# A change to a kernel

A Trainium2 kernel in raw Bass. Each change is traced through the code before it is run; then its result is given, and at the end why.

## The inputs

From the reference program:

~~~python
D_MODEL = 1024
BATCH = 1
SEQ = 2048
DEPTH = 1
D_MIX = D_MODEL
D_CONV = D_MIX // 2
D_REC = D_MIX - D_CONV
CONV_WIDTH = 31
REC_EXPAND = 128
REC_HEADS = D_REC // REC_EXPAND
REC_DK = REC_EXPAND
REC_DV = D_REC // REC_HEADS
CHUNK = 64
D_IN = 2 * D_CONV + 4 * D_REC
IN_SPLITS = (D_CONV, 2 * D_CONV, 2 * D_CONV + D_REC, 2 * D_CONV + 2 * D_REC, 2 * D_CONV + 3 * D_REC)
N_GROUPS = 4
EXPERTS_PER_GROUP = 8
N_EXPERTS = N_GROUPS * EXPERTS_PER_GROUP
TOP_K = 2
D_EXPERT = D_MODEL // 4
EXPERT_BLOCK = 128
EPS = 1e-6
kernel_name = "hybrid_conv_hgrn2_hmoe_adaln"
_drawn_inputs = setup_inputs
def setup_inputs(seed: int = 0) -> dict:
    key = jax.random.key(seed)
    ks = jax.random.split(key, 24)
    nrm = jax.random.normal
    f32 = jnp.float32
    L, D = DEPTH, D_MODEL
    return {
        "x": nrm(ks[0], (BATCH, SEQ, D), f32),
        "c": nrm(ks[1], (BATCH, D), f32),
        "w_ada": nrm(ks[2], (L, D, 6 * D), f32) * (0.5 * D ** -0.5),
        "b_ada": nrm(ks[3], (L, 6 * D), f32) * 0.01,
        "g_pre_mix": 1.0 + 0.01 * nrm(ks[4], (L, D), f32),
        "g_post_mix": 1.0 + 0.01 * nrm(ks[5], (L, D), f32),
        "w_in": nrm(ks[6], (L, D, D_IN), f32) * D ** -0.5,
        "dw_kernel": nrm(ks[7], (L, CONV_WIDTH, D_CONV), f32) * CONV_WIDTH ** -0.5,
        "dw_bias": nrm(ks[8], (L, D_CONV), f32) * 0.01,
        "conv_ln_gain": 1.0 + 0.01 * nrm(ks[9], (L, D_CONV), f32),
        "conv_ln_bias": nrm(ks[10], (L, D_CONV), f32) * 0.01,
        "lb_logits": nrm(ks[11], (L + 1, D_REC), f32) * 0.1,
        "rec_norm_gain": 1.0 + 0.01 * nrm(ks[12], (L, REC_DV), f32),
        "w_out": nrm(ks[13], (L, D_MIX, D), f32) * D_MIX ** -0.5,
        "g_pre_ffn": 1.0 + 0.01 * nrm(ks[14], (L, D), f32),
        "g_post_ffn": 1.0 + 0.01 * nrm(ks[15], (L, D), f32),
        "w_router_group": nrm(ks[16], (L, D, N_GROUPS), f32) * D ** -0.5,
        "b_router_group": nrm(ks[17], (L, N_GROUPS), f32) * 0.01,
        "w_router_expert": nrm(ks[18], (L, D, N_EXPERTS), f32) * D ** -0.5,
        "b_router_expert": nrm(ks[19], (L, N_EXPERTS), f32) * 0.01,
        "w_gate": nrm(ks[20], (L, N_EXPERTS, D, D_EXPERT), f32) * D ** -0.5,
        "w_up": nrm(ks[21], (L, N_EXPERTS, D, D_EXPERT), f32) * D ** -0.5,
        "w_down": nrm(ks[22], (L, N_EXPERTS, D_EXPERT, D), f32) * D_EXPERT ** -0.5,
    }
def setup_inputs(seed=0):
    import zlib
    import numpy as np
    out = dict(_drawn_inputs(seed))
    spreads = {}
    factors = {'g_post_mix': 3.306,
     'dw_bias': 2.996,
     'conv_ln_gain': 3.862,
     'conv_ln_bias': 3.623,
     'lb_logits': 3.434,
     'rec_norm_gain': 3.389,
     'g_post_ffn': 8.0,
     'b_router_expert': 2.958}
    for name, (base, spread) in spreads.items():
        noise = np.random.default_rng([zlib.crc32(name.encode()), seed]).standard_normal(out[name].shape)
        drawn = base * np.exp(spread * noise) if base else spread * noise
        out[name] = __import__('jax').numpy.asarray(drawn.astype(out[name].dtype))
    for name, factor in factors.items():
        out[name] = (out[name] * factor).astype(out[name].dtype)
    return out
~~~

## The kernel

This version passes the check below. Parts that the changes do not touch are left out, as marked.

~~~python
import concourse.bass as bass
from concourse import mybir
from contextlib import ExitStack
F32 = mybir.dt.float32
F32R = mybir.dt.float32r
I32 = mybir.dt.int32
U32 = mybir.dt.uint32
BF16 = mybir.dt.bfloat16
ALU = mybir.AluOpType
ACT = mybir.ActivationFunctionType
AX = mybir.AxisListType
P = 128
D = 1024
KD = D // P
SEQ = 2048
DC = 512
NCH = DC // P
NH = 4
CW = 31
HALO = CW - 1
T = 512
NB = SEQ // T
NT = T // P
CH = 64
NTILES = SEQ // P
NG, NEG = 4, 8
NE = NG * NEG
FE = 256
NR = NG + NE
# ... lines 30 to 49 left out
class Chain:
    def __init__(self, eng, sem, base=0):
        self.eng, self.sem, self.base, self.n = eng, sem, base, 0
    def step(self, ins):
        ins.then_inc(self.sem, 1)
        self.n += 1
# ... lines 56 to 60 left out
def mixer_phase(nc, ap, c):
    with ExitStack() as ctx:
        sb = lambda n, s, d=F32: ctx.enter_context(nc.sbuf_tensor(n, s, d))
        def sem(n):
            c.mixer_sems.append(ctx.enter_context(nc.semaphore(n)))
            return c.mixer_sems[-1]
# ... lines 67 to 72 left out
        NSLOT = 3
        win, win_rest = overlaid("win", [P, NSLOT, 2 * D])
        tiles, win_high = overlaid("tiles", [P, NSLOT, 2 * D])
        piece_view = lambda w: w.rearrange("p (k n) -> p k n", k=KD)
        xt = win[:, 2].rearrange("p (a n) -> p a n", a=2)
        yt = tiles[:, 1].rearrange("p (a n) -> p a n", a=2)
# ... lines 79 to 90 left out
        qd, ki, ke = by_head(0), by_head(1), by_head(2)
# ... lines 92 to 96 left out
        sums = sb("sums", [P, 48])
        early = c.logits[:].rearrange("p t n -> p (t n)")
        cond = c.cols[:, VEC["c"][0]:VEC["c"][1]]
        mod, lbt = early[:, KD:7 * KD], early[:, 7 * KD:7 * KD + 4 * NCH].rearrange("p (a n) -> p a n", a=4)
        bank = [ctx.enter_context(nc.psum_tensor(f"bank{i}", [P, 512], F32)) for i in range(4)]
        pS = ctx.enter_context(nc.psum_tensor("pS", [P, 512], F32))
        pO = ctx.enter_context(nc.psum_tensor("pO", [P, 512], F32))
        bank += [pS, pO]
        pD = ctx.enter_context(nc.psum_tensor("pD", [P, 512], F32))
        pT = ctx.enter_context(nc.psum_tensor("pT", [P, 512], F32))
        vec_in, mask_step, turned, cols_ready, cond_ready = (
            sem(n) for n in ("vec_in", "mask_step", "turned", "cols_ready", "cond_ready"))
        lb_in = sem("lb_in")
        ada_in = [sem(f"ada_in{i}") for i in range(4)] + [sem(f"ada_late_in{i}") for i in range(3)]
        route_in, act_passed = sem("route_in"), sem("act_passed")
        ada_used, ada_summed, ada_cols_done, scale1_ready, mod_ready = (
            sem(n) for n in ("ada_used", "ada_summed", "ada_cols_done", "scale1_ready", "mod_ready"))
        GROUP = P // 4
        cond_wide = early[:, 8 * NR:8 * NR + KD * GROUP].rearrange("p (k n) -> p k n", k=KD)
        EARLY_VECS, SPLIT_VEC = ("c", "b_ada", "g_pre_mix"), VEC["g_pre_mix"][1]
        ROW_ORDER = (0, 1, 2, 3, 6, 7, 8, 9)
        rows_done = lambda p: (ada_used, 4 * (ROW_ORDER.index(p) + 1))
        mod_step, diag_ready, row_done, bias_ready = (
            sem(n) for n in ("mod_step", "diag_ready", "row_done", "bias_ready"))
        x_in = [sem(f"x_in{i}") for i in range(NT)]
# ... lines 122 to 135 left out
        rT_ready, rin_ready, logit_ready, logit_saved = sem("rT_ready"), sem("rin_ready"), sem("logit_ready"), sem("logit_saved")
# ... lines 137 to 139 left out
        score_ready, masked, keT_psum, keT_ready = sem("score_ready"), sem("masked"), sem("keT_psum"), sem("keT_ready")
        dstate_ready, state_ready, o_ready, o_saved = sem("dstate_ready"), sem("state_ready"), sem("o_ready"), sem("o_saved")
        o_squared, o_ms, o_rstd, o_gated = sem("o_squared"), sem("o_ms"), sem("o_rstd"), sem("o_gated")
        oT_psum, yT_rec, yT_conv = sem("oT_psum"), sem("yT_rec"), sem("yT_conv")
        a_norm, a_out, a_ln = (sem(n) for n in ("a_norm", "a_out", "a_ln"))
# ... lines 145 to 150 stand in the diff
        w_d = ap["w_in"][0].rearrange("(k p) n -> p k n", p=P)
        NPIECE = 12
        GATE, Q, FG, VI, GG = DC, 2 * DC, 3 * DC, 4 * DC, 5 * DC
        PIECES = [((j * P, P), (GATE + j * P, P)) for j in range(NCH)]
        PIECES += [((Q + j * P, P), (FG + j * P, P)) for j in range(NH)]
# ... lines 156 to 188 left out
        tile_no = lambda t, w: t * NT - 2 + w
        def present(kind, at, t):
            if kind in TILE_WORK:
                return at[0] >= (2 if t == 0 else 0) and (t < NB or at[0] < 2)
            if kind in NEXT_WORK:
                return t < NB - 1
            if kind in FIRST_WORK:
                return t == 0
# ... lines 197 to 203 stand in the diff
        def bank_of(unit, t):
            kind, i, half = unit
# ... lines 206 to 211 stand in the diff
            if kind == "T":
                return hT_raw[half], (t + 1) * NT + i + 1
            if kind == "y":
                return y_normed, 2 * tile_no(t, i) + half + 1
            if kind == "r":
                return rin_ready, 2 * tile_no(t, i) + half + 1
            if kind == "l":
                return logit_saved, tile_no(t, i) + 1
# ... lines 220 to 228 left out
        def _(sp):
# ... lines 230 to 234 left out
            def load_piece(t, j):
# ... lines 236 to 238 left out
                at = 0
                for a, n in PIECES[j]:
                    sp.dma_start(piece_view(win[:, j % NSLOT])[:, :, at:at + n], w_d[:, :, a:a + n]).then_inc(win_in[j % NSLOT], 16)
# ... lines 242 to 258 left out
            sp.wait_ge(proj_ready, NB * AU)
# ... lines 260 to 266 left out
        def _(pool):
            def load_residual(t, w):
                pool.dma_start(xres[:, w % 2], x_d[tile_no(t, w) * P:tile_no(t, w) * P + P, :]).then_inc(res_in[w % 2], 16)
# ... lines 270 to 272 left out
            def store(t, ws):
                if t < NB:
                    pool.wait_ge(proj_ready, (t + 1) * AU)
                else:
                    pool.wait_ge(rT_ready, 2 * tile_no(t, 0))
                    for s in xn_stored:
                        pool.wait_ge(s, 8 * tile_no(t, 0))
                for w in ws[:2]:
                    load_residual(t, w)
                for w in ws:
                    g = tile_no(t, w)
                    rows = slice(g * P, (g + 1) * P)
                    pool.wait_ge(x1_ready, g + 1)
                    pool.dma_start(x1_d[rows, :], yt[:, w % 2]).then_inc(x1_stored[w % 2], 16)
                    pool.wait_ge(xn_ready, g + 1)
                    pool.dma_start(xn_d[rows, :], xres[:, w % 2]).then_inc(xn_stored[w % 2], 16)
# ... lines 289 to 320 left out
            pool.dma_start(c.brow[0:1, NG:NR], ap["b_router_expert"]).then_inc(route_in, 16)
# ... lines 322 to 329 left out
            for s in x1_stored + xn_stored:
                pool.wait_ge(s, NB * 32)
            pool.wait_ge(y_cleared, (NTILES + 1) * 16)
        @block.tensor
        def _(pe):
# ... lines 335 to 369 left out
            def ada_columns(m):
# ... lines 371 to 374 left out
                if m == 5:
                    pe.wait_ge(masked, NB * NT)
# ... lines 377 to 391 left out
            def piece_half(t, n):
                j, half = n // 2, n % 2
                high, rest = piece_view(win_high[:, j % NSLOT]), piece_view(win_rest[:, j % NSLOT])
# ... lines 395 to 404 left out
                else:
                    for s in range(2):
                        tok = slice((2 * half + s) * P, (2 * half + s + 1) * P)
# ... lines 408 to 413 left out
            def first_quarter(n, s):
# ... lines 415 to 417 left out
                high, rest = piece_view(win_high[:, 0]), piece_view(win_rest[:, 0])
                cols, tok = slice(n * P, (n + 1) * P), slice(s * 256, (s + 1) * 256)
# ... lines 420 to 432 left out
            def y_half(t, w, half):
                if half == 0:
                    pe.wait_ge(wo_in, 16)
                    pe.wait_ge(yT_rec, tile_no(t, w) + 1)
                    pe.wait_ge(yT_conv, tile_no(t, w) + 1)
# ... lines 438 to 442 left out
            def router_turn(t, i):
                pe.wait_ge(xn_ready, tile_no(t, i) + 1)
                for half in range(2):
                    out = take("r", i, half, t)
                    for j in range(4):
                        k = half * 4 + j
                        last = nc.tensor.transpose(out[:, j * P:(j + 1) * P], xres[:, i % 2, k * P:(k + 1) * P], c.ident[:])
                    last.then_inc(rT_ready, 1)
# ... lines 451 to 458 stand in the diff
                wait(pe, masked, t * NT)
                for k in range(NCH):
                    last = nc.tensor.matmul(pS[:], c.ones[:], cv[:, k, :], start=(k == 0), stop=(k == NCH - 1))
                last.then_inc(mean_ready, 1)
            def variance(t):
# ... lines 464 to 468 left out
            def scores(t, i):
                tok = slice(i * P, (i + 1) * P)
                if i == 0:
                    pe.wait_ge(exp_used, (t + 1) * 3 * NH)
                    pe.wait_ge(centred, (t + 1) * NCH)
                    if t == 0:
                        pe.wait_ge(mod_ready, 1)
                    wait(pe, yT_rec, t * NT)
# ... lines 477 to 484 stand in the diff
                    last = nc.tensor.transpose(pT[:, h * P:(h + 1) * P], ke[:, h, tok], c.ident[:])
                last.then_inc(keT_psum, 1)
            def state_sums(t, i):
# ... lines 488 to 492 left out
                for h in range(NH):
                    at = (i % 2) * 512 + h * P
# ... lines 495 to 500 left out
            def outputs(t, i):
# ... lines 502 to 511 left out
                at = i * P
# ... lines 513 to 529 left out
            def gain_rows():
# ... lines 531 to 535 left out
                for k in range(KD):
                    last = nc.tensor.matmul(bank[2][0:1, 0:NR], c.shift2[:, k:k + 1], c.wroute[:, k, :],
# ... lines 538 to 541 left out
            def bias_rows():
                pe.wait_ge(*taken[3])
                pe.wait_ge(bias_ready, 1)
                nc.tensor.matmul(bank[3][:, 0:NR], c.ones[0:1, :], c.brow[0:1, :], start=True, stop=True).then_inc(row_done, 1)
                taken[3] = mod_ready, 3
# ... lines 547 to 562 stand in the diff
                for kind, *at in FIRST if t == 0 else TAIL if t == NB else FINAL if t == NB - 1 else MIDDLE:
                    if not present(kind, at, t):
                        continue
                    if kind == "T":
                        turn_in(t + 1, *at)
                    elif kind == "piece":
                        piece_half(t + 1, *at)
                    elif kind in FIRST_WORK:
                        {"ada": ada_half, "columns": middle_columns, "rows": gain_rows, "bias": bias_rows}[kind](*at)
# ... lines 572 to 578 stand in the diff
            nc.tensor.transpose(pS[:, 0:SPLIT_VEC], tmp[0:SPLIT_VEC, 0:P], c.ident[0:SPLIT_VEC, 0:SPLIT_VEC]).then_inc(turned, 1)
            for i in range(2):
                turn_in(0, i)
# ... lines 582 to 592 left out
            last.then_inc(turned, 1)
# ... lines 594 to 608 left out
        def _(act):
# ... lines 610 to 626 left out
            def high_input(t, i):
                tok = slice(i * P, (i + 1) * P)
                for half in range(2):
                    act.wait_ge(hT_raw[half], t * NT + i + 1)
                A(hT_high[:, :, tok], hT[:, :, tok], ACT.Copy).then_inc(hT_split, 1)
            def split_piece(t, j):
                act.wait_ge(win_in[j % NSLOT], win_bytes(t, j))
                if j == 1 and t > 0:
                    act.wait_ge(logit_ready, tile_no(t - 1, 3) + 1)
# ... lines 636 to 642 left out
                A(win_high[:, j % NSLOT], win[:, j % NSLOT], ACT.Copy).then_inc(high_ready, 1)
            def gates(t):
# ... lines 645 to 650 left out
                for h in range(NH):
# ... lines 652 to 657 left out
                    A(qd[:, h], bank[n % 4][:], ACT.Copy).then_inc(q_parts, 1)
                    act.wait_ge(proj_ready, t * AU + n + 2)
                    A(ki[:, h], bank[(n + 1) % 4][:], ACT.Sigmoid).then_inc(q_parts, 1)
                    split_piece(t, NCH + h + 2)
                for h in range(NH):
                    n = t * NH + h
                    act.wait_ge(q_parts, 3 * n + 3)
                    A(ki[:, h], ki[:, h], ACT.Identity, scale=c.oneless[:, h:h + 1], bias=c.lb[:, h:h + 1]).then_inc(forget_ready, 1)
                    act.wait_ge(forget_ready, n + 1)
                    act.wait_ge(q_gated, n + 1)
                    A(ke[:, h], ki[:, h], ACT.Identity, scale=-1.0, bias=c.ones[:, 0:1]).then_inc(ke_ready, 1)
                for j in range(2):
                    for half in range(2):
# ... lines 671 to 673 left out
                        A(v[:, 2 * half:2 * half + 2, j * 256:(j + 1) * 256], src, ACT.Copy).then_inc(v_ready, 1)
# ... lines 675 to 686 left out
            def save_row(rows, p, columns, parts=(0, 1)):
                act.wait_ge(*rows_done(p))
                wait(act, ada_cols_done, columns)
                for r in parts:
                    A(c.grow[:, r * 512:(r + 1) * 512], rows[r][:], ACT.Copy).then_inc(row_saved, 1)
            def log_forget(t, h):
                act.wait_ge(ke_ready, t * NH + h + 1)
                A(ki[:, h], ki[:, h], ACT.Ln).then_inc(logf_ready, 1)
            def head_exps(t, h):
# ... lines 696 to 699 left out
                A(scr[:, 0:T], ki[:, h], ACT.Exp).then_inc(exp_ready, 1)
                A(decay[:, h], ki[:, h, CH - 1::CH], ACT.Exp).then_inc(exp_ready, 1)
                A(scr[:, T:2 * T], ki[:, h], ACT.Exp, scale=-1.0).then_inc(exp_ready, 1)
            def end_exp(t, h):
                act.wait_ge(diff_ready, t * NH + h + 1)
                A(tmp[:], tmp[:], ACT.Exp).then_inc(end_ready, 1)
            def y_sums(t, w):
                g = tile_no(t, w)
                ch = Chain(act, a_out, 7 * g)
                if w < 2:
                    act.wait_ge(proj_ready, min(t + 1, NB) * AU)
# ... lines 711 to 713 left out
                wait(act, logit_ready, g - 1)
# ... lines 715 to 721 left out
            def x1_sums(t, w):
# ... lines 723 to 726 left out
                for half in range(2):
                    cols = slice(half * 512, (half + 1) * 512)
                    ch.link(A(xres[:, w % 2, cols], yt[:, w % 2, cols], ACT.Square, accum_out=sums[:, 16 + half:17 + half]))
# ... lines 730 to 733 left out
            def router_in(t, w):
                g = tile_no(t, w)
                act.wait_ge(x1_stored[w % 2], t * 32 + 16 * (w // 2))
# ... lines 737 to 742 stand in the diff
            def variance(t):
                act.wait_ge(var_ready, t + 1)
                A(sq[:, 0, :], pO[:], ACT.Ln, bias=c.epsc[:], scale=1.0 / DC).then_inc(a_ln, 1)
# ... lines 746 to 752 left out
            def save_keys(t, i):
# ... lines 754 to 756 left out
                A(scr[:, (i % 2) * 512:(i % 2 + 1) * 512], pT[:], ACT.Copy).then_inc(keT_ready, 1)
            def square_outputs(t, i):
# ... lines 759 to 767 left out
            def save_turned(t, i):
                act.wait_ge(oT_psum, t * NT + i + 1)
                wait(act, y_ready, 2 * (t * NT + i) - 2)
                A(yT[:, i % 2, NH:, :], (pT, pD)[i % 2][:].rearrange("p (h n) -> p h n", h=NH), ACT.Copy,
                  scale=col("rec_norm_gain", 0)).then_inc(yT_rec, 1)
            FIRST = [("ln", 0), ("ln", 1), ("ln", 2), ("end", 0), ("exps", 0), ("xsum", 0), ("ln", 3), ("sq", 0), ("exps", 1),
                     ("end", 1), ("xsum", 1), ("exps", 2), ("end", 2), ("sq", 1), ("raw", 0), ("row",), ("end", 3),
                     ("sq", 2), ("exps", 3), ("sq", 3), ("split", 0), ("xsum", 2), ("high", 0), ("key", 0), ("var",),
# ... lines 776 to 795 stand in the diff
            def steps(t):
                for kind, *at in FIRST if t == 0 else TAIL if t == NB else FINAL if t == NB - 1 else MIDDLE:
                    if not present(kind, at, t):
                        continue
                    if kind in NEXT_WORK:
                        {"xsum": x_sums, "raw": raw_input, "high": high_input, "split": split_piece}[kind](t + 1, *at)
                    elif kind in FIRST_WORK:
# ... lines 803 to 809 stand in the diff
            act.wait_ge(cols_ready, 1)
            A(cond_wide[:, 0:KD, 0:1], cond.unsqueeze(2), ACT.Silu)
            A(cond, cond, ACT.Silu).then_inc(cond_ready, 1)
# ... lines 813 to 833 left out
        def _(dve):
# ... lines 835 to 838 left out
            def ada_sums(m, halves=(0, 1)):
                if m in (2, 5):
                    dve.wait_ge(proj_ready, AU if m == 2 else NB * AU)
                for half in halves:
                    p = 2 * m + half
                    dve.wait_ge(*ada_load(p))
                    for k in range(4):
# ... lines 846 to 848 left out
                        else:
                            mod_chain.sync()
                            ins = V.scalar_tensor_tensor(out=ada_acc[m], in0=w, scalar=factor, in1=ada_acc[m],
# ... lines 852 to 863 left out
            def rest_of_input(t, i):
                dve.wait_ge(hT_split, t * NT + i + 1)
                tok = slice(i * P, (i + 1) * P)
# ... lines 867 to 871 left out
            def conv(t):
# ... lines 873 to 877 left out
                def taps(pair, w0, w1):
                    for w in range(w0, w1):
                        for j in pair:
# ... lines 881 to 886 left out
                            else:
                                dve.wait_ge(conv_step, done[j])
                                ins = V.scalar_tensor_tensor(out=cv[:, j], in0=u[:, j, w:w + T], scalar=tap, in1=cv[:, j],
# ... lines 890 to 928 left out
            def head_gates(t):
                for h in range(NH):
                    dve.wait_ge(q_parts, (t * NH + h) * 3 + 2)
                    V.tensor_tensor(qd[:, h], qd[:, h], ke[:, h], ALU.mult).then_inc(q_gated, 1)
            def scan(t, h):
                dve.wait_ge(logf_ready, t * NH + h + 1)
                V.tensor_tensor_scan(ki[:, h], c.restart[:], ki[:, h], 0.0, ALU.mult, ALU.add).then_inc(b_ready, 1)
            def to_end(t, h):
# ... lines 937 to 941 left out
                V.tensor_tensor(tmp[:].rearrange("p (n k) -> p n k", k=CH),
                                b3[:, :, CH - 1:CH].to_broadcast([P, T // CH, CH]), b3, ALU.subtract).then_inc(diff_ready, 1)
            def decayed(t, h):
# ... lines 945 to 947 left out
                V.tensor_tensor(qd[:, h], qd[:, h], scr[:, 0:T], ALU.mult).then_inc(exp_used, 1)
                dve.wait_ge(exp_ready, 3 * n + 3)
                dve.wait_ge(diff_ready, n + 1)
                V.tensor_tensor(ki[:, h], ke[:, h], scr[:, T:2 * T], ALU.mult).then_inc(exp_used, 1)
# ... lines 952 to 954 left out
            def y_norm(t, w):
# ... lines 956 to 965 left out
                V.tensor_tensor(yt[:, w % 2], yt[:, w % 2], xres[:, w % 2], ALU.add).then_inc(x1_ready, 1)
            def x1_norm(t, w):
                dve.wait_ge(x1_rstd, 2 * tile_no(t, w) + 2)
                V.tensor_scalar(xres[:, w % 2], yt[:, w % 2], sums[:, 14 + w % 2:15 + w % 2], None, ALU.mult).then_inc(xn_ready, 1)
            def save_logits(t, w):
                g = tile_no(t, w)
                dve.wait_ge(logit_ready, g + 1)
                V.tensor_tensor(c.logits[:, g, :],
                                place("l", w, 0, t)[:, 0:NR], c.brow[:], ALU.add).then_inc(logit_saved, 1)
            def centre(t):
                dve.wait_ge(mean_ready, t + 1)
                for k in range(NCH):
                    V.scalar_tensor_tensor(out=cv[:, k], in0=pS[:], scalar=-1.0 / DC, in1=cv[:, k],
# ... lines 979 to 983 left out
            def place_conv(t, i):
                wait(dve, y_ready, 2 * (t * NT + i) - 2)
                if i == 0:
# ... lines 987 to 993 stand in the diff
            def next_state(t, i, s):
                m = 2 * i + s
                dve.wait_ge(dstate_ready, t * 2 * NT + 2 * i + 2)
# ... lines 997 to 999 left out
                for h in range(NH):
                    hc = slice(h * P, (h + 1) * P)
                    last = V.scalar_tensor_tensor(out=c.state[:, 1 - s, hc], in0=c.state[:, s, hc],
# ... lines 1003 to 1013 left out
            def output_squares(t, i):
                dve.wait_ge(o_squared, t * NT + i + 1)
                V.tensor_reduce(sums[:, 32 + 4 * i:36 + 4 * i], tmp[:].rearrange("p (h n) -> p h n", h=NH), axis=AX.X, op=ALU.add).then_inc(o_ms, 1)
            def gate_outputs(t, i):
                dve.wait_ge(o_rstd, t * NT + i + 1)
                dve.wait_ge(g_parts, (t + 1) * 4)
                for h in range(NH):
                    hc = slice(h * P, (h + 1) * P)
# ... lines 1022 to 1024 left out
            FIRST = [("scan", 0), ("scan", 1), ("diff", 0), ("centre",), ("head", 0), ("diff", 1), ("xnorm", 0), ("scan", 2),
                     ("head", 1), ("diff", 2), ("scan", 3), ("xnorm", 1), ("head", 2), ("diff", 3), ("ada", 0),
                     ("raw", 0), ("head", 3), ("ada", 1), ("state", 0, 0), ("mask", 0), ("raw", 1), ("xnorm", 2),
                     ("state", 0, 1), ("scale",), ("osave", 0), ("mask", 1), ("raw", 2), ("xnorm", 3), ("oms", 0),
                     ("state", 1, 0), ("mods",), ("state", 1, 1), ("osave", 1), ("gateo", 0), ("raw", 3), ("oms", 1),
# ... lines 1030 to 1036 stand in the diff
                     ("diff", 2), ("raw", 3), ("scan", 3), ("head", 2), ("diff", 3), ("scale",), ("head", 3),
                     ("ynorm", 0), ("mask", 0), ("state", 0, 0), ("place", 0), ("x1norm", 0), ("state", 0, 1),
                     ("ynorm", 1), ("mask", 1), ("osave", 0), ("state", 1, 0), ("oms", 0), ("gateo", 0),
                     ("state", 1, 1), ("logit", 0), ("osave", 1), ("x1norm", 1), ("mask", 2), ("state", 2, 0),
# ... lines 1041 to 1047 stand in the diff
                     ("ynorm", 0), ("mask", 0), ("state", 0, 0), ("place", 0), ("x1norm", 0), ("state", 0, 1),
                     ("ynorm", 1), ("mask", 1), ("osave", 0), ("state", 1, 0), ("oms", 0), ("gateo", 0),
                     ("state", 1, 1), ("logit", 0), ("osave", 1), ("x1norm", 1), ("mask", 2), ("state", 2, 0),
                     ("place", 1), ("oms", 1), ("gateo", 1), ("logit", 1), ("state", 2, 1), ("ynorm", 2), ("osave", 2),
                     ("x1norm", 2), ("mask", 3), ("oms", 2), ("gateo", 2), ("place", 2), ("state", 3, 0), ("ynorm", 3),
                     ("osave", 3), ("logit", 2), ("x1norm", 3), ("oms", 3), ("state", 3, 1), ("gateo", 3),
                     ("logit", 3), ("place", 3), ("late", 1)]
            TAIL = [("group",), ("ynorm", 0), ("x1norm", 0), ("expert",), ("ynorm", 1), ("x1norm", 1), ("last",), ("logit", 0), ("logit", 1)]
            def steps(t):
                for kind, *at in FIRST if t == 0 else TAIL if t == NB else FINAL if t == NB - 1 else MIDDLE:
# ... lines 1058 to 1073 left out
            def modulation():
# ... lines 1075 to 1078 left out
                mod_chain.step(V.scalar_tensor_tensor(out=c.scale2[:], in0=m_of(4), scalar=1.0, in1=cols("g_pre_ffn"),
                                                      op0=ALU.add, op1=ALU.mult))
                mod_chain.step(V.tensor_copy(c.shift2[:], m_of(3)))
                mod_chain.link(V.tensor_tensor(c.gcol[:, 0:KD], m_of(2), cols("g_post_mix"), ALU.mult))
                for r in range(2):
                    for j in range(4):
                        k = 4 * r + j
                        last = V.tensor_scalar(diag[r][:, j * P:(j + 1) * P], c.ident[:], c.gcol[:, k:k + 1], None, ALU.mult)
                    last.then_inc(diag_ready, 1)
            def gains():
                for r in range(2):
                    dve.wait_ge(row_done, r + 1)
                    mod_chain.step(V.tensor_copy(c.grow[:, r * 512:(r + 1) * 512], bank[r][:]))
                dve.wait_ge(row_done, 3)
                V.tensor_tensor(c.brow[0:1, :], c.brow[0:1, :], bank[2][0:1, 0:NR], ALU.add).then_inc(bias_ready, 1)
                for k in range(KD):
                    mod_chain.step(V.tensor_scalar(c.wroute[:, k, :], c.wroute[:, k, :], c.scale2[:, k:k + 1], None, ALU.mult))
                mod_chain.sync()
                dve.sem_inc(mod_ready, 1)
            def bias_to_rows():
                dve.wait_ge(row_done, 4)
                mod_chain.link(V.tensor_copy(c.brow[:], bank[3][:, 0:NR]))
                dve.sem_inc(mod_ready, 1)
            def first_groups():
                dve.wait_ge(ln_normed, NB * NCH)
                dve.wait_ge(logit_saved, NTILES - 2)
# ... lines 1105 to 1114 left out
            dve.wait_ge(turned, 1)
# ... lines 1116 to 1124 left out
            dve.wait_ge(turned, 2)
# ... lines 1126 to 1164 left out
    V, n = nc.vector, rows.stop - rows.start
# ... lines 1166 to 1173 left out
    V, n = nc.vector, rows.stop - rows.start
    link(V.scalar_tensor_tensor(out=c.e8[0][:, rows], in0=c.e8[2][:, rows], scalar=-1e30, in1=c.e8[0][:, rows], op0=ALU.mult, op1=ALU.add))
# ... lines 1176 to 1181 left out
    V, tiles = nc.vector, rows.stop - rows.start
    best, index, diff, cand, onehot = best[:, rows], c.t16[1][:, rows], diff[:, rows], cand[:, rows], onehot[:, rows]
    wide = lambda a: a.unsqueeze(2).to_broadcast([P, tiles, n])
    link(V.tensor_reduce(best, values, axis=AX.X, op=ALU.max))
# ... lines 1186 to 1188 left out
    link(V.tensor_reduce(index, cand, axis=AX.X, op=ALU.min))
    link(V.tensor_tensor(onehot, cand, wide(index), ALU.is_equal))
EARLY_ROWS = 8
EARLY, LATE = slice(0, NTILES - 2), slice(NTILES - 2, NTILES)
def routing_stage(nc, ap, c):
    with ExitStack() as ctx:
        sb = lambda n, s, d=F32: ctx.enter_context(nc.sbuf_tensor(n, s, d))
        sem = c.sem
        psum = lambda n: ctx.enter_context(nc.psum_tensor(n, [P, 512], F32))
        NA = 2 * NTILES
        GROUP, NEAR = 8, 20
        lane, blk, turn_of = sb("lane", [P, P], BF16), sb("blk", [P, TAB], BF16), sb("turn_of", [P, NA], BF16)
        here, after, beyond = sb("here", [P, 1]), sb("after", [P, 1]), sb("beyond", [P, 1])
# ... lines 1202 to 1254 left out
    def route_scalar(act):
        A = nc.scalar.activation
# ... lines 1257 to 1263 left out
        A(one16[:], c.ones[:], ACT.Copy).then_inc(route_act_step, 1)
# ... lines 1265 to 1270 left out
        def place(q):
            part = slice(GROUP * q, GROUP * q + GROUP)
            act.wait_ge(equal_ready, q + 1)
            A(at_blk[:, part, 0], at_blk[:, part, 0], ACT.Copy, scale=here[:]).then_inc(table_ready, 1)
# ... lines 1275 to 1289 left out
        A(c.weight_turned[:], pw[0:NA, 0:P], ACT.Copy).then_inc(weight_saved, 1)
        act.wait_ge(weight_saved, 1)
        act.dma_start(ap["weight"].rearrange("(t p) a -> t (p a)", p=P), c.weight_turned[:]).then_inc(c.weight_stored, 16)
    def route_tensor(pe):
# ... lines 1294 to 1300 left out
        nc.tensor.matmul(pc[:, 0:NE], one16[:], cum[:, :, NTILES - 1], start=True, stop=True).then_inc(rank_ready, 1)
        nc.tensor.matmul(pr[:], behind[:], flat(hot[:]), start=True, stop=False)
        nc.tensor.matmul(pr[:], one16[:], flat(cum[:]), start=False, stop=True).then_inc(rank_ready, 1)
        for first, past, tables, rows in ((0, 8, 1, 2), (8, 16, 2, 3), (NEAR, 24, 4, 3), (16, NEAR, 4, 4), (24, NA, 5, 4)):
            pe.wait_ge(table_ready, tables)
            pe.wait_ge(row_ready, rows)
# ... lines 1307 to 1313 left out
        nc.tensor.transpose(pw[0:NA, 0:P], weight[:].rearrange("p k t -> p (k t)"), c.ident[:]).then_inc(weight_psum, 1)
    def route_vector(dve):
        V = nc.vector
# ... lines 1317 to 1375 left out
        L(V.scalar_tensor_tensor(out=spare[:], in0=total[:], scalar=2.0, in1=block_end[:, NE - 1:NE], op0=ALU.mult, op1=ALU.subtract))
# ... lines 1377 to 1383 left out
        V.scalar_tensor_tensor(out=upto[1][:], in0=rank[:], scalar=after[:], in1=counted[:], op0=ALU.is_le, op1=ALU.mult)
        L(V.scalar_tensor_tensor(out=upto[2][:], in0=block_end[:], scalar=here[:], in1=listed[:], op0=ALU.is_le, op1=ALU.mult))
# ... lines 1386 to 1394 left out
        L(V.scalar_tensor_tensor(out=col[:, 2:3], in0=third[:], scalar=float(-NE * WSLOTS), in1=col[:, 2:3], op0=ALU.mult, op1=ALU.add))
        at = 0
# ... lines 1397 to 1410 left out
def load_residual(eng, ap, c, parts):
    for n in parts:
        if 2 * n < EARLY_ROWS:
            rows = c.x1_early[:, 2 * n:2 * n + 2]
        elif n < NTILES // 2 - 1:
            rows = c.x1_all[:, 2 * n - EARLY_ROWS:2 * n - EARLY_ROWS + 2]
        else:
            rows = c.late_rows[:, 0:2 * D].rearrange("p (t n) -> p t n", t=2)
        eng.dma_start(rows, ap["x1"][2 * n * P:(2 * n + 2) * P, :]
                      .rearrange("(t p) n -> p t n", p=P)).then_inc(c.x1_in, 16)
def fetch_rows(nc, pool, ap, c, b, s, n):
    nc.gpsimd.tensor_copy(c.rows[:, s:s + 1], c.block_token[:, bass.ds(b, 1)]).then_inc(c.row_copied, 1)
# ... lines 1423 to 1431 left out
def expert_stage(nc, ap, c):
    sb = c.kept_tensor
    sem = c.sem
# ... lines 1435 to 1452 left out
    py = [psum("py0"), psum("py1")]
# ... lines 1454 to 1466 left out
        both = eng.value_load(c.block_rank[0:1, bass.ds(b, 1)], min_val=0, max_val=NE * WSLOTS - 1)
# ... lines 1468 to 1616 left out
    def expert_scalar(act):
        A = nc.scalar.activation
        def round_weights(b, slot, q):
            if not (isinstance(b, int) and b == 0):
                act.wait_ge(quarter_done, 4 * b - 3 + q)
            A(w_high[:, QK * q:QK * q + QK, :], c.wgu[:, bass.ds(slot, 1), QK * q:QK * q + QK, :].rearrange("p a k n -> p (a k) n"),
              ACT.Copy).then_inc(w_high_ready, 1)
# ... lines 1624 to 1630 left out
        def round_input(b, half):
            act.wait_ge((x_raw_act, x_raw_dve)[half], b + 1)
            A(x_high[:, 4 * half:4 * half + 4, :], x_raw[:, 4 * half:4 * half + 4, :], ACT.Copy).then_inc(x_high_ready, 1)
# ... lines 1634 to 1638 left out
        def save(b, s, half, times):
# ... lines 1640 to 1643 left out
            A(yb[:, s, half * 512:(half + 1) * 512], py[half][:], ACT.Copy, scale=c.row_weight[:, s:s + 1]).then_inc(y_saved, 1)
# ... lines 1645 to 1686 left out
        V = nc.vector
# ... lines 1688 to 1748 left out
def combine_stage(nc, ap, c, out):
    sem = c.sem
# ... lines 1751 to 1760 left out
    y_in = [sem(f"y_in{i}") for i in range(NTILES)]
    out_stored, squared, logged, rstd_ready, gated, out_ready = (
        sem(n) for n in ("out_stored", "squared2", "logged", "rstd_ready", "gated", "out_ready"))
# ... lines 1764 to 1768 left out
    def combine_sync(sp):
# ... lines 1770 to 1783 left out
        sp.wait_ge(out_stored, NTILES * 16)
    def combine_scalar(act):
        A = nc.scalar.activation
        act.preload_act_table_set("natural_log_exp_and_others")
        def save(i):
            n = ON_PE.index(i)
            for half in range(2):
                act.wait_ge(summed, 2 * n + half + 1)
                A(c.x1_of(i)[:, half * 512:(half + 1) * 512], c.pairs[n % 3][half][:], ACT.Copy).then_inc(sum_saved, 1)
        for g, group in enumerate(GROUPS):
# ... lines 1794 to 1801 left out
            for i in group:
                if i in ON_PE:
# ... lines 1804 to 1807 left out
                    A(rstd_diag(n), c.ident[:], ACT.Copy, scale=rstd[:, i:i + 1]).then_inc(diag_made, 1)
# ... lines 1809 to 1835 left out
        V = nc.vector
# ... lines 1837 to 1865 left out
        c.ident, c.ones, c.causal = (sb(n, [P, P]) for n in ("ident", "ones", "causal"))
# ... lines 1867 to 1871 left out
        c.logits = sb("logits", [P, NTILES, NR])
# ... lines 1873 to 1906 left out
        c.sem = lambda n: ctx.enter_context(nc.semaphore(n))
# ... lines 1908 to 1967 left out
~~~

## The check

Each version is built for the chip and then run in the instruction-level simulator with its race detector on. The run must end, and the outputs must be finite and agree with the reference within bounds. A version can fail by a data race, a semaphore race, a deadlock, NaN or inf, wrong values, a read of memory that it has not written, or a refusal by the build. The simulator fills memory that was never written with NaN and refuses most reads of bytes that still belong to an earlier tile.

## Change 1, to the kernel above

~~~diff
--- before.py
+++ after.py
@@ -145,6 +145,7 @@
         conv_step, q_gated, ke_ready, y_normed, diff_ready = (
             sem(n) for n in ("conv_step", "q_gated", "ke_ready", "y_normed", "diff_ready"))
         row_saved, col_read, vec_late_in = sem("row_saved"), sem("col_read"), sem("vec_late_in")
+        logit_rows, logit_rows_saved = sem("logit_rows"), sem("logit_rows_saved")
         CONV_STEPS, MASK_STEPS = NCH * CW + 2 * NCH, 12
         block = ctx.enter_context(nc.Block())
         x_d, x1_d, xn_d = ap["x"][0], ap["x1"], ap["xn"]
@@ -197,7 +198,7 @@
             if kind in LAST_WORK:
                 return t == NB - (kind == "late")
             return t < NB
-        TILE_WORK = ("y", "r", "l", "ysum", "x1sum", "rin", "ynorm", "x1norm", "logit")
+        TILE_WORK = ("y", "r", "l", "lt", "lsave", "ysum", "x1sum", "rin", "ynorm", "x1norm", "logit")
         NEXT_WORK = ("T", "piece", "xsum", "raw", "high", "split", "xnorm", "input", "rest")
         FIRST_WORK = ("ada", "columns", "rows", "bias", "mods", "gains", "row", "bcopy")
         LAST_WORK = ("late", "last", "group", "expert")
@@ -206,6 +207,8 @@
             if kind == "T":
                 return 2 * (1 if i == 3 else i) + half if t < 0 else 2 + half
             return i % 4 if kind == "A" else 2 * (i % 2) + half
+        across = lambda t, w: t < NB - 1 or t == NB - 1 and w < 2
+        across_before = lambda t, w: max(0, tile_no(t, w))
         place = lambda kind, i, half, t: bank[bank_of((kind, i, half), t)]
         def reader(unit, t):
             kind, i, half = unit
@@ -451,8 +454,23 @@
             def logits(t, i):
                 pe.wait_ge(rin_ready, 2 * tile_no(t, i) + 2)
                 out = take("l", i, 0, t)
+                if across(t, i):
+                    for k in range(KD):
+                        at = k % 2 * CH
+                        last = nc.tensor.matmul(out[at:at + NR, 0:P], c.wroute[:, k, :], yt[:, i % 2, k * P:(k + 1) * P],
+                                                start=k < 2, stop=k >= KD - 2, skip_group_check=True)
+                        if k >= KD - 2:
+                            last.then_inc(logit_rows, 1)
+                    return
                 for k in range(KD):
                     last = nc.tensor.matmul(out[:, 0:NR], yt[:, i % 2, k * P:(k + 1) * P], c.wroute[:, k, :], start=(k == 0), stop=(k == KD - 1))
+                last.then_inc(logit_ready, 1)
+            def turn_logits(t, i):
+                pe.wait_ge(logit_rows_saved, across_before(t, i) + 1)
+                out = place("l", i, 0, t)
+                for g in range(2):
+                    rows = slice(g * CH, g * CH + NR)
+                    last = nc.tensor.matmul(out[:, 0:NR], yt[rows, i % 2, 0:P], c.ident[rows, rows], start=(g == 0), stop=(g == 1))
                 last.then_inc(logit_ready, 1)
             def mean(t):
                 pe.wait_ge(conv_step, (t + 1) * CONV_STEPS)
@@ -477,8 +495,12 @@
                 else:
                     pe.wait_ge(masked, t * NT + i)
                 for h in range(NH):
-                    last = nc.tensor.matmul(pS[:, h * P:(h + 1) * P], ki[:, h, tok], qd[:, h, tok], start=True, stop=True)
-                last.then_inc(score_ready, 1)
+                    for s in range(2):
+                        a, b = i * P + s * CH, h * P + s * CH
+                        last = nc.tensor.matmul(pS[s * CH:(s + 1) * CH, b:b + CH], ki[:, h, a:a + CH], qd[:, h, a:a + CH],
+                                                start=True, stop=True, skip_group_check=True)
+                        if h == NH - 1:
+                            last.then_inc(score_ready, 1)
                 if i > 0:
                     pe.wait_ge(state_ready, t * 2 * NT + 2 * i)
                 for h in range(NH):
@@ -547,16 +569,16 @@
             FIRST = [("mean",), ("ada", 0), ("ada", 1), ("T", 0), ("var",), ("A", 0), ("T", 1), ("B", 0), ("O", 0), ("T", 2),
                      ("A", 1), ("columns",), ("B", 1), ("T", 3), ("O", 1), ("A", 2), ("oT", 0), ("B", 2), ("rows",),
                      ("O", 2), ("oT", 1), ("y", 2, 0), ("y", 2, 1), ("bias",), ("A", 3), ("y", 3, 0), ("y", 3, 1),
-                     ("B", 3), ("r", 2), ("O", 3), ("l", 2), ("piece", 0), ("r", 3), ("oT", 2), ("oT", 3), ("l", 3),
+                     ("B", 3), ("r", 2), ("O", 3), ("l", 2), ("r", 3), ("lt", 2), ("piece", 0), ("oT", 2), ("l", 3), ("oT", 3), ("lt", 3),
                      ("piece", 1)]
             MIDDLE = [("y", 0, 0), ("T", 0), ("mean",), ("T", 1), ("y", 0, 1), ("T", 2), ("var",), ("T", 3), ("y", 1, 0),
                      ("y", 1, 1), ("A", 0), ("B", 0), ("O", 0), ("r", 0), ("A", 1), ("B", 1), ("l", 0), ("O", 1),
-                     ("A", 2), ("oT", 0), ("r", 1), ("B", 2), ("l", 1), ("y", 2, 0), ("oT", 1), ("O", 2), ("y", 2, 1),
-                     ("y", 3, 0), ("A", 3), ("y", 3, 1), ("B", 3), ("r", 2), ("O", 3), ("l", 2), ("piece", 0),
-                     ("r", 3), ("oT", 2), ("oT", 3), ("l", 3), ("piece", 1)]
+                     ("A", 2), ("lt", 0), ("oT", 0), ("r", 1), ("B", 2), ("l", 1), ("y", 2, 0), ("oT", 1), ("lt", 1), ("O", 2), ("y", 2, 1),
+                     ("y", 3, 0), ("A", 3), ("y", 3, 1), ("B", 3), ("r", 2), ("O", 3), ("l", 2), ("r", 3), ("lt", 2), ("piece", 0),
+                     ("oT", 2), ("l", 3), ("oT", 3), ("lt", 3), ("piece", 1)]
             FINAL = [("y", 0, 0), ("mean",), ("y", 0, 1), ("var",), ("y", 1, 0), ("y", 1, 1), ("A", 0), ("B", 0), ("O", 0),
-                     ("r", 0), ("A", 1), ("B", 1), ("l", 0), ("O", 1), ("A", 2), ("oT", 0), ("r", 1), ("B", 2),
-                     ("l", 1), ("y", 2, 0), ("oT", 1), ("O", 2), ("y", 2, 1), ("y", 3, 0), ("A", 3), ("y", 3, 1),
+                     ("r", 0), ("A", 1), ("B", 1), ("l", 0), ("O", 1), ("A", 2), ("lt", 0), ("oT", 0), ("r", 1), ("B", 2),
+                     ("l", 1), ("y", 2, 0), ("oT", 1), ("lt", 1), ("O", 2), ("y", 2, 1), ("y", 3, 0), ("A", 3), ("y", 3, 1),
                      ("B", 3), ("r", 2), ("O", 3), ("l", 2), ("r", 3), ("oT", 2), ("oT", 3), ("l", 3)]
             TAIL = [("y", 0, 0), ("y", 0, 1), ("y", 1, 0), ("y", 1, 1), ("last",), ("r", 0), ("l", 0), ("r", 1), ("l", 1)]
             def steps(t):
@@ -572,7 +594,7 @@
                     elif kind in LAST_WORK:
                         ada_columns(5)
                     else:
-                        {"y": y_half, "r": router_turn, "l": logits, "mean": mean, "var": variance, "A": scores, "B": state_sums,
+                        {"y": y_half, "r": router_turn, "l": logits, "lt": turn_logits, "mean": mean, "var": variance, "A": scores, "B": state_sums,
                          "O": outputs, "oT": turn_outputs}[kind](t, *at)
             pe.wait_ge(mask_step, 2)
             pe.wait_ge(vec_in, 16 * len(EARLY_VECS))
@@ -737,6 +759,9 @@
                 for half in range(2):
                     act.wait_ge(rT_ready, 2 * g + half + 1)
                     A(yt[:, w % 2, half * 512:(half + 1) * 512], place("r", w, half, t)[:], ACT.Copy).then_inc(rin_ready, 1)
+            def save_logit_rows(t, w):
+                act.wait_ge(logit_rows, 2 * across_before(t, w) + 2)
+                A(yt[0:CH + NR, w % 2, 0:P], place("l", w, 0, t)[0:CH + NR, 0:P], ACT.Copy).then_inc(logit_rows_saved, 1)
             def squares(t, k):
                 act.wait_ge(centred, t * NCH + k + 1)
                 A(sq[:, k, :], cv[:, k], ACT.Square).then_inc(squared, 1)
@@ -776,20 +801,20 @@
                      ("raw", 1), ("raw", 2), ("xsum", 3), ("osq", 0), ("key", 1), ("gate",), ("high", 1), ("orstd", 0),
                      ("osq", 1), ("key", 2), ("turned", 0), ("raw", 3), ("orstd", 1), ("turned", 1), ("ysum", 2),
                      ("high", 2), ("key", 3), ("high", 3), ("x1sum", 2), ("osq", 2), ("ysum", 3), ("rin", 2),
-                     ("x1sum", 3), ("orstd", 2), ("osq", 3), ("orstd", 3), ("rin", 3), ("turned", 2), ("split", 1),
-                     ("turned", 3)]
+                     ("x1sum", 3), ("orstd", 2), ("lsave", 2), ("osq", 3), ("orstd", 3), ("rin", 3), ("turned", 2), ("lsave", 3),
+                     ("split", 1), ("turned", 3)]
             MIDDLE = [("ln", 0), ("xsum", 0), ("xsum", 1), ("ln", 1), ("ln", 2), ("raw", 0), ("end", 0), ("exps", 0), ("xsum", 2),
                      ("raw", 1), ("sq", 0), ("sq", 1), ("sq", 2), ("xsum", 3), ("sq", 3), ("raw", 2), ("exps", 1),
                      ("end", 1), ("raw", 3), ("ln", 3), ("exps", 2), ("end", 2), ("var",), ("ysum", 0), ("exps", 3),
                      ("end", 3), ("gate",), ("key", 0), ("x1sum", 0), ("ysum", 1), ("key", 1), ("rin", 0), ("osq", 0),
-                     ("high", 0), ("orstd", 0), ("x1sum", 1), ("key", 2), ("turned", 0), ("rin", 1), ("osq", 1),
-                     ("high", 1), ("orstd", 1), ("high", 2), ("split", 0), ("turned", 1), ("ysum", 2), ("x1sum", 2),
-                     ("high", 3), ("osq", 2), ("key", 3), ("orstd", 2), ("ysum", 3), ("rin", 2), ("x1sum", 3),
-                     ("osq", 3), ("orstd", 3), ("rin", 3), ("split", 1), ("turned", 2), ("turned", 3)]
+                     ("high", 0), ("orstd", 0), ("x1sum", 1), ("lsave", 0), ("key", 2), ("turned", 0), ("rin", 1), ("osq", 1),
+                     ("high", 1), ("lsave", 1), ("orstd", 1), ("high", 2), ("split", 0), ("turned", 1), ("ysum", 2), ("x1sum", 2),
+                     ("high", 3), ("osq", 2), ("key", 3), ("orstd", 2), ("ysum", 3), ("rin", 2), ("x1sum", 3), ("lsave", 2),
+                     ("osq", 3), ("orstd", 3), ("rin", 3), ("turned", 2), ("lsave", 3), ("split", 1), ("turned", 3)]
             FINAL = [("ln", 0), ("ln", 1), ("ln", 2), ("end", 0), ("exps", 0), ("sq", 0), ("sq", 1), ("sq", 2), ("sq", 3),
                      ("exps", 1), ("end", 1), ("ln", 3), ("exps", 2), ("end", 2), ("var",), ("ysum", 0), ("exps", 3),
                      ("end", 3), ("gate",), ("key", 0), ("x1sum", 0), ("ysum", 1), ("key", 1), ("rin", 0), ("osq", 0),
-                     ("orstd", 0), ("x1sum", 1), ("key", 2), ("turned", 0), ("rin", 1), ("osq", 1), ("orstd", 1),
+                     ("orstd", 0), ("x1sum", 1), ("lsave", 0), ("key", 2), ("turned", 0), ("rin", 1), ("osq", 1), ("lsave", 1), ("orstd", 1),
                      ("turned", 1), ("ysum", 2), ("x1sum", 2), ("osq", 2), ("key", 3), ("orstd", 2), ("ysum", 3),
                      ("rin", 2), ("x1sum", 3), ("osq", 3), ("orstd", 3), ("rin", 3), ("turned", 2), ("turned", 3)]
             TAIL = [("ysum", 0), ("x1sum", 0), ("ysum", 1), ("rin", 0), ("x1sum", 1), ("rin", 1)]
@@ -803,7 +828,7 @@
                         save_row(bank[0:2], 9, 3)
                     else:
                         {"ln": log_forget, "exps": head_exps, "end": end_exp, "sq": squares, "var": variance, "gate": conv_gate,
-                         "ysum": y_sums, "x1sum": x1_sums, "rin": router_in, "key": save_keys, "osq": square_outputs,
+                         "ysum": y_sums, "x1sum": x1_sums, "rin": router_in, "lsave": save_logit_rows, "key": save_keys, "osq": square_outputs,
                          "orstd": outputs_rstd, "turned": save_turned}[kind](t, *at)
             load_late_vectors(act)
             act.wait_ge(mask_step, MASK_STEPS)
@@ -987,7 +1012,7 @@
                     dve.wait_ge(ln_out, (t + 1) * NCH)
                 V.tensor_copy(yT[:, i % 2, 0:NH, :], cv[:, :, i * P:(i + 1) * P]).then_inc(yT_conv, 1)
             def mask(t, i):
-                dve.wait_ge(score_ready, t * NT + i + 1)
+                dve.wait_ge(score_ready, 2 * (t * NT + i + 1))
                 V.copy_predicated(c.scoreT[:, i % 2].rearrange("p (h n) -> p h n", h=NH),
                                   c.causal[:].bitcast(I32).unsqueeze(1).to_broadcast([P, NH, P]),
                                   pS[:].rearrange("p (h n) -> p h n", h=NH)).then_inc(masked, 1)
@@ -1030,7 +1055,7 @@
                      ("mask", 2), ("state", 2, 0), ("gateo", 1), ("place", 0), ("gains",), ("rest", 0), ("input", 0),
                      ("input", 1), ("osave", 2), ("place", 1), ("state", 2, 1), ("input", 2), ("ynorm", 2),
                      ("x1norm", 2), ("bcopy",), ("place", 2), ("oms", 2), ("place", 3), ("mask", 3), ("state", 3, 0),
-                     ("input", 3), ("ynorm", 3), ("logit", 2), ("state", 3, 1), ("x1norm", 3), ("osave", 3),
+                     ("input", 3), ("ynorm", 3), ("state", 3, 1), ("x1norm", 3), ("logit", 2), ("osave", 3),
                      ("gateo", 2), ("oms", 3), ("gateo", 3), ("rest", 1), ("logit", 3)]
             MIDDLE = [("xnorm", 0), ("scan", 0), ("xnorm", 1), ("diff", 0), ("raw", 0), ("centre",), ("xnorm", 2), ("raw", 1),
                      ("head", 0), ("scan", 1), ("diff", 1), ("xnorm", 3), ("raw", 2), ("scan", 2), ("head", 1),
@@ -1041,7 +1066,7 @@
                      ("input", 0), ("place", 1), ("oms", 1), ("input", 1), ("gateo", 1), ("input", 2), ("logit", 1),
                      ("state", 2, 1), ("ynorm", 2), ("osave", 2), ("rest", 0), ("x1norm", 2), ("mask", 3), ("oms", 2),
                      ("input", 3), ("gateo", 2), ("place", 2), ("state", 3, 0), ("ynorm", 3), ("osave", 3),
-                     ("logit", 2), ("x1norm", 3), ("oms", 3), ("state", 3, 1), ("gateo", 3), ("logit", 3),
+                     ("x1norm", 3), ("logit", 2), ("oms", 3), ("state", 3, 1), ("gateo", 3), ("logit", 3),
                      ("place", 3), ("rest", 1)]
             FINAL = [("scan", 0), ("diff", 0), ("late", 0), ("centre",), ("head", 0), ("scan", 1), ("diff", 1), ("scan", 2),
                      ("head", 1), ("diff", 2), ("scan", 3), ("head", 2), ("diff", 3), ("scale",), ("head", 3),
~~~

### Trace

1. The hunks in order.
- Semaphores `logit_rows` and `logit_rows_saved` are added.
- `TILE_WORK` gains "lt" and "lsave".
- `across(t, w)` and `across_before = max(0, tile_no)` are added.
- `logits`, across path: 8 matmuls into `out[at:at+36, 0:128]`, `at` 0 or 64, two increments of `logit_rows`.
- `turn_logits`: two matmuls from `yt[0:36]` and `yt[64:100]` into `out[:, 0:36]` of the same bank, then `logit_ready`.
- `scores`: 64×64 blocks into `pS`, two increments of `score_ready`.
- PE lists gain "lt"; ("r", 3) moves ahead of ("piece", 0). PE dispatch gains "lt".
- `save_logit_rows`: ACT copies PSUM `[0:100, 0:128]` to `yt[0:100, w%2, 0:128]`.
- ACT lists gain "lsave"; ("split", 1) moves. ACT dispatch gains "lsave".
- `mask` waits for a doubled count.
- DVE FIRST and MIDDLE move ("logit", 2) behind ("x1norm", 3).

2. Counts. `tile_no = 4t - 2 + w`. Across tiles are t=0 w=2,3 (g=0,1), t=1,2 all four (g=2..9), t=3 w=0,1 (g=10,11). They are contiguous from 0. After tile g `logit_rows` is 2g+2, matching `2 * across_before + 2`: 2 at g=0, 12 at g=5, 24 at g=11. `logit_rows_saved` reaches g+1, matching the PE wait. FINAL holds "lt" and "lsave" for w=0,1 only; TAIL has none. `logit_ready` rises once per tile in order: lt(0..11), then direct "l" for g=12..15. `score_ready` rises twice per tile, both at h=3; `mask` waits 2, 4, ..., 32. The counts agree.

3. Intermediate values. Both waits target the full even value, and each semaphore has a single incrementing engine. An odd value is never awaited, and no wait has two possible sources.

4. Shapes. Across matmul: lhsT `c.wroute[:, k, :]` is [128, 36], rhs [128, 128], output [36, 128] at partition 0 or 64. Even k sum at 0..35, odd k at 64..99; `start=k < 2` opens each group once. The Trainium skill, "PSUM — Partial Sum Buffer", states that the first matmul clears bits only in the quadrants it writes: quadrants 0,1 against 2,3, so the groups are independent. `scores` writes partitions 0..63 at column `h*128` and 64..127 at `h*128+64`, each a single start/stop matmul; clearing bits leaves data intact.

5. What does `save_logit_rows` read? `place("l", w, 0, t)[0:CH + NR, 0:P]` is partitions 0..99. The across matmuls write 0..35 and 64..99; partitions 36..63 are not written by them. The bank is `2*(i%2)`, bank 0 or 2, the same bank that `router_turn` half 0 filled on all 128 partitions with `out[:, j * P:(j + 1) * P]` just before. So 36..63 hold finite transposed data under the same tensor name, and `turn_logits` never reads those rows. No unwritten byte is read here.

6. What does `mask` read? All of `pS[:]`, while `scores` now writes only the diagonal 64×64 blocks. The off-diagonal blocks hold what `mean` wrote with `matmul(pS[:], c.ones[:], ...)` over the whole bank. They are finite. Do they reach `scoreT`? Only where `c.causal` is nonzero. The construction of `c.causal` is left out. `ki` is scaled by `Exp(scale=-1.0)` of a scan restarted by `c.restart`, and `to_end` works in chunks of CH, so cross-chunk scores were meaningless before; the printed lines point to a block mask but do not prove it.

7. `turn_logits` values. lhsT `yt[rows, i%2, 0:128]` is [36, 128], rhs `c.ident[rows, rows]` is [36, 36] starting at the same partition; `ident[64:100, 64:100]` is an identity. The output is the sum of both transposes, [128, 36], the correct logits.

8. `turn_logits` tiling. The g=0 matmul has operands starting at partition 0, the g=1 matmul at partition 64, each with K=36. The Trainium skill, "TensorE: Matmul & The Clock Gate", states that the row tile follows the operands' start partition, and that small-K matmuls in distinct row groups run concurrently. These are row tiles 0 and 64. Both write `out[:, 0:NR]`: the same bank, all four quadrants, the same 36 columns. They are adjacent in the PE stream with no wait and no increment between them; only `last` increments `logit_ready`. The PSUM page of step 4 says that different row tiles cannot access one bank at the same time, that software must synchronise them, and that such a pair raised the collision error at four or more fp32 columns. Here there are 36. Start and end in program order do not prevent overlap. This is a PSUM bank conflict, first at lt(2) of t=0, and present on every schedule. By contrast, the pairs in `logits` and `scores` use all 128 input partitions and differ only in column tile, on disjoint partitions, which is allowed.

9. Bank reuse between "l" and "lt". `turn_logits` uses `place`, not `take`; it waits `logit_rows_saved`, which ACT raises on the read itself, so the overwrite is ordered. Steps between: FIRST and MIDDLE have ("r", 3) between l2 and lt2, on banks 2,3 against bank 0. Between l0 and lt0 stand ("O", 1), ("A", 2); between l1 (bank 2) and lt1 stand ("y", 2, 0) on bank 0 and ("oT", 1). After lt, a taker waits `logit_saved`, which follows `logit_ready`. `take` itself is left out.

10. `yt` hazards. The ACT write to `yt[0:100, w%2, 0:128]` waits `logit_rows` 2g+2, raised on the k=6 and k=7 matmuls; matmuls complete in program order, so the k=0 read is done. For w=0,1 the next writer of that slot is `y_sums` of g+2, which has `wait(act, logit_ready, g - 1)`: value g+1, raised by lt(g). The PE read is covered. `split_piece` at j=1 waits for `logit_ready` of tile 3, now lt3, and sits after ("lsave", 3).

11. Cycles, MIDDLE. lt0 needs lsave0, behind ACT ("x1sum", 1) and ("orstd", 0), which need y(1) and O0, both earlier on PE. ("key", 2) follows lsave0 and needs A2, before lt0. DVE ("logit", 0) precedes ("osave", 1), ("x1norm", 1), ("mask", 2); lt0 needs none of these, unless ("O", 1) does, and its waits are left out. lt1 needs lsave1, behind ("osq", 1), ("high", 1), ("rin", 1): O1, ("input", 1) and r1 all come earlier. ("y", 2, 0) takes bank 0 after ("logit", 0), which follows lt0. r3 precedes lt2 and needs ("x1norm", 3), now moved ahead of ("logit", 2). FINAL keeps the old DVE order, with w=2 direct. lt3 needs lsave3, after ("turned", 2), whose oT2 is earlier. No cycle shows in the printed lines.

12. Weighing. Counts, values and ordering close. The mask of step 6 is unseen. The two row-tile matmuls of step 8 write one bank with nothing between them, on every run, beginning in block 0. The forecast is a failure by PSUM bank conflict in `turn_logits`.

Verdict before the run: it fails with a data race (chance of passing: 33 in 100).

### Result

The version failed with a data race.

~~~text
PsumBankConflict: PSUM bank conflict (core 0): PE WRITE(bank0) and the earlier PE WRITE(bank0) both use PSUM bank 0, partitions 0-31, and nothing orders them: the earlier instruction is PE instruction #1202 and engine PE is only synchronized with PE instructions through #1193. PSUM collision: two Tensor Engine matmuls from different row tiles (stationary operands at SBUF partitions 0 and 64, tiling mode 64x128) write the same PSUM bank quadrant (partitions 0-127 and 0-127) without ordering. The PE array runs different row tiles of one tiling mode concurrently; on trn2 this is NRT error 1004 (PSUM_COLLISION) at 4 or more fp32 columns per matmul and silently wrong sums at 1-2 columns.
Prior Instruction I-1755 :  PE Matmult wait:S[logit_rows_saved]>=1 out=[dt.float32@bank0_set:[[512, 128], [1, 36]]] in=[dt.float32@ident_set:[[128, 36], [1, 36]], dt.float32@tiles_set+2048:[[6144, 36], [1, 128]]] start_tensor_calc=True stop_tensor_calc=False tile_size=(64, 128) tile_position=(0, 0) 
Current Instruction I-1756 :  PE Matmult out=[dt.float32@bank0_set:[[512, 128], [1, 36]]] in=[dt.float32@ident_set+8256:[[128, 36], [1, 36]], dt.float32@tiles_set+395264:[[6144, 36], [1, 128]]] start_tensor_calc=False stop_tensor_calc=True tile_size=(64, 128) tile_position=(64, 0)  update:S[logit_ready]++1
~~~

## Trying a fix

Step 8 found this fault: I-1755 and I-1756 are the two `turn_logits` matmuls of tile 0, row tiles 0 and 64 on bank0. The repair must use one row tile; spanning partitions 0..99 in both matmuls does so, while the column slice of `c.ident` still selects the rows.

~~~diff
--- before.py
+++ after.py
@@ -471,5 +471,5 @@
                 for g in range(2):
                     rows = slice(g * CH, g * CH + NR)
-                    last = nc.tensor.matmul(out[:, 0:NR], yt[rows, i % 2, 0:P], c.ident[rows, rows], start=(g == 0), stop=(g == 1))
+                    last = nc.tensor.matmul(out[:, 0:NR], yt[0:CH + NR, i % 2, 0:P], c.ident[0:CH + NR, rows], start=(g == 0), stop=(g == 1))
                 last.then_inc(logit_ready, 1)
             def mean(t):
~~~

Both matmuls now contract 100 partitions from partition 0, so they share one full-height row tile and accumulate in queue order. Rows 36..63 of `yt` are now read: `save_logit_rows` writes them with the finite transposes left in the bank, and the zeros of `c.ident` cancel them. No count changes. The remaining risk is a fault hidden later: the left-out `take`, `outputs` or `c.causal`, or a cycle in the reordered lists. Chance of passing: 80 in 100.

The patched version passed the check.

The run confirms that two matmuls over one full-height row tile pass; the patched version was not run on a chip. The patch cures the fault; the 64×64 `scores` and the step orders stay. "The repair must use one row tile" is too strong: an increment on the first matmul and a wait before the second would order them too. No other printed place shows the slip.

## Why change 1 failed

The rule that decides the case stands in the Trainium skill, "PSUM — Partial Sum Buffer": different row tiles may not access one bank at the same time, and software must order them; queue order does not. Before the change, `logits` contracted over all 128 partitions, so its matmuls were one row tile.

A run on a chip would meet the fault too: the page reports error 1004 from 4 fp32 columns up, and this pair writes 36 (not run on a chip).

The trace in hindsight. Step 8 decided it, with the right pair, bank and first trip.

Step 11 holds one false link: "("high", 1) ... ("input", 1)". The printed `high_input` waits on `hT_raw[half]` and itself raises `hT_split`, which `rest_of_input` waits for. The finding of no cycle survives.

Step 5 holds for the failing version; in the patched version `turn_logits` does read rows 36..63, and they meet zeros of `c.ident`.

Step 6 rested on the unprinted `c.causal`, step 9 on the unprinted `take`, step 10 on the unprinted write of `yt` in `y_sums`, and step 11 on the unprinted waits of `outputs`. The patched version keeps the 64×64 `scores`, the mask and the step orders, and its pass settles these doubts for the simulator only. The trace named no second fault.

To carry over. When two matmuls run in different row tiles, as when their operands start at partitions 0 and 64, check whether they write the same PSUM bank quadrant with no wait for the first before the second. Program order on TensorE does not separate row tiles of one tiling mode.
